# A change to a kernel

A Trainium2 kernel in Tile. Each change is traced through the code before it is run; then its result is given, and at the end why.

## The inputs

From the reference program:

~~~python
D_MODEL = 1024
BATCH = 1
SEQ = 256
DEPTH = 2
CHUNK = 64
N_A = DEPTH // 2
N_B = DEPTH - N_A
N_DENSE = (DEPTH + 1) // 2
N_MOE = DEPTH // 2
GMLP_CHUNK = 128
A_FFN = 6 * D_MODEL
A_HALF = A_FFN // 2
A_GROUPS = 8
A_GROUP_DIM = A_HALF // A_GROUPS
B_HEAD_DIM = 64
B_HEADS = D_MODEL // B_HEAD_DIM
Q_BLOCK = 128
D_FF = ((8 * D_MODEL // 3 + 255) // 256) * 256
N_EXPERTS = 8
TOP_K = 2
D_EXPERT = 7 * D_MODEL // 2
RMS_EPS = 1e-6
NEG_INF = -1e30
kernel_name = "yoco_gmlp_fox_moe_trunk"
_drawn_inputs = setup_inputs
def setup_inputs(seed: int = 0) -> dict:
    key = jax.random.key(seed)
    ks = jax.random.split(key, 24)
    def dense(k, shape, fan_in, s=1.0):
        return jax.random.normal(k, shape, jnp.float32) * (s * fan_in ** -0.5)
    def gain(k, shape):
        return 1.0 + 0.02 * jax.random.normal(k, shape, jnp.float32)
    return {
        "x": jax.random.normal(ks[0], (BATCH, SEQ, D_MODEL), jnp.float32),
        "a_norm_g": gain(ks[1], (N_A, D_MODEL)),
        "a_w_in": dense(ks[2], (N_A, D_MODEL, A_FFN), D_MODEL),
        "a_v_norm_g": gain(ks[3], (N_A, A_HALF)),
        "a_w_spatial": dense(ks[4], (N_A, A_GROUPS, GMLP_CHUNK, GMLP_CHUNK), GMLP_CHUNK, 0.5),
        "a_b_spatial": 1.0 + 0.1 * jax.random.normal(ks[5], (N_A, A_GROUPS, GMLP_CHUNK), jnp.float32),
        "a_w_out": dense(ks[6], (N_A, A_HALF, D_MODEL), A_HALF),
        "f_norm_g": gain(ks[7], (N_DENSE, D_MODEL)),
        "f_w_in": dense(ks[8], (N_DENSE, D_MODEL, 2 * D_FF), D_MODEL),
        "f_w_out": dense(ks[9], (N_DENSE, D_FF, D_MODEL), D_FF),
        "kv_norm_g": gain(ks[10], (D_MODEL,)),
        "kv_w": dense(ks[11], (D_MODEL, 2 * D_MODEL + B_HEADS), D_MODEL),
        "kv_b_f": 4.0 + 0.1 * jax.random.normal(ks[12], (B_HEADS,), jnp.float32),
        "k_norm_g": gain(ks[13], (B_HEAD_DIM,)),
        "b_norm_g": gain(ks[14], (N_B, D_MODEL)),
        "b_w_in": dense(ks[15], (N_B, D_MODEL, 2 * D_MODEL), D_MODEL),
        "q_norm_g": gain(ks[16], (N_B, B_HEAD_DIM)),
        "b_w_out": dense(ks[17], (N_B, D_MODEL, D_MODEL), D_MODEL),
        "m_norm_g": gain(ks[18], (N_MOE, D_MODEL)),
        "m_w_router": dense(ks[19], (N_MOE, D_MODEL, N_EXPERTS), D_MODEL),
        "m_w_in": dense(ks[20], (N_MOE, N_EXPERTS, D_MODEL, 2 * D_EXPERT), D_MODEL),
        "m_w_out": dense(ks[21], (N_MOE, N_EXPERTS, D_EXPERT, D_MODEL), D_EXPERT),
    }
def setup_inputs(seed=0):
    import zlib
    import numpy as np
    out = dict(_drawn_inputs(seed))
    spreads = {}
    factors = {'a_v_norm_g': 3.438,
     'kv_norm_g': 8.0,
     'kv_b_f': 3.807,
     'k_norm_g': 5.066,
     'b_norm_g': 4.507,
     'q_norm_g': 8.0,
     'm_norm_g': 2.68}
    for name, (base, spread) in spreads.items():
        noise = np.random.default_rng([zlib.crc32(name.encode()), seed]).standard_normal(out[name].shape)
        drawn = base * np.exp(spread * noise) if base else spread * noise
        out[name] = __import__('jax').numpy.asarray(drawn.astype(out[name].dtype))
    for name, factor in factors.items():
        out[name] = (out[name] * factor).astype(out[name].dtype)
    return out
~~~

## The kernel

This version passes the check below. Parts that the changes do not touch are left out, as marked.

~~~python
from contextlib import ExitStack
import numpy as np
import concourse.bacc as bacc
import concourse.bass as bass
import concourse.tile as tile
from concourse import mybir
from concourse._compat import with_exitstack
from concourse.bass_utils import run_bass_kernel_spmd
from concourse.masks import make_identity
F32 = mybir.dt.float32
F32R = mybir.dt.float32r
BF16 = mybir.dt.bfloat16
I32 = mybir.dt.int32
U32 = mybir.dt.uint32
AF = mybir.ActivationFunctionType
ALU = mybir.AluOpType
AX = mybir.AxisListType
P = 128
D = 1024
KT = D // P
T = 256
TT = T // P
A_HALF = 3072
GD = 384
NG = 8
D_FF = 2816
NF = D_FF // 256
NH = 16
HD = 64
NE = 8
D_EXP = 3584
NJ = D_EXP // 256
EPS = 1e-6
FAR = 1e30
HE = HD + 2
BIG = TT * NH * HE
UNIT = 2048
HALF = 1024
N_BIG = 14
N_PARTS = 6
MAGIC = float(0x5F3759DF)
class Stream:
    def __init__(self, nc, big, parts_pool, units, depth):
        self.nc, self.big, self.pool, self.units = nc, big, parts_pool, units
        self.raw, self.parts = [], []
        self.low = nc.vector
        self.next = self.col = 0
        self.set_depth(depth)
    def set_depth(self, depth):
        self.depth = depth
        self.fill()
    def fill(self):
        while len(self.raw) < self.depth and self.next < len(self.units):
            u = self.units[self.next]
            self.next += 1
            if callable(u):
                u()
                continue
            f = u.shape[1]
            t = self.big.tile([P, BIG], F32, name="w_raw", tag="big")
            self.nc.sync.dma_start(t[:, :f], u)
            self.raw.append((t, f))
    def split(self):
        rest = self.split_high()
        return bool(rest and rest())
    def split_high(self):
        if not self.raw:
            return None
        t, f = self.raw[0]
        n = f if f <= HALF else f // 2
        src = t[:, self.col : self.col + n]
        hi = self.pool.tile([P, HALF], F32R, name="w_hi", tag="hi")
        lo = self.pool.tile([P, HALF], F32R, name="w_lo", tag="lo")
        self.nc.scalar.copy(hi[:, :n], src)
        self.parts.append((hi[:, :n], lo[:, :n]))
        self.col += n
        done = self.col == f
        if done:
            self.raw.pop(0)
            self.col = 0
        def rest(low=None, fill=True):
            (low or self.low).tensor_sub(lo[:, :n], src, hi[:, :n].bitcast(F32))
            if done and fill:
                self.fill()
            return True
        return rest
    def ahead(self, held=0, limit=N_PARTS):
        while len(self.parts) < min(N_PARTS - held, limit) and self.split():
            pass
    def take(self, held=0, limit=N_PARTS):
        self.ahead(held + 1 if self.parts else held, limit)
        return self.parts.pop(0)
    def take_one(self):
        if not self.parts:
            self.split()
        return self.parts.pop(0)
def phase(nc, pool, size):
    nc.gpsimd.memset(pool.tile([P, size // 4], F32, name="phase"), 0.0)
@with_exitstack
def trunk(ctx: ExitStack, tc: tile.TileContext, a, out):
    nc = tc.nc
    ctx.enter_context(tc.manual_schedule())
    PS = bass.MemoryType.PSUM
    const = ctx.enter_context(tc.tile_pool(name="const", bufs=1))
    bigp = ctx.enter_context(tc.tile_pool(name="bigp", bufs=N_BIG))
    parts_pool = ctx.enter_context(tc.tile_pool(name="parts", bufs=N_PARTS))
    gains = ctx.enter_context(tc.tile_pool(name="gains", bufs=1))
    small = ctx.enter_context(tc.tile_pool(name="small", bufs=2))
    pads = ctx.enter_context(tc.tile_pool(name="pads", bufs=1))
    phase(nc, pads, 64)
    xnp = ctx.enter_context(tc.tile_pool(name="xnp", bufs=4))
    ps_mm = ctx.enter_context(tc.tile_pool(name="psmm", bufs=2, space=PS))
    ps_aux = ctx.enter_context(tc.tile_pool(name="psaux", bufs=2, space=PS))
    ps_acc = ctx.enter_context(tc.tile_pool(name="psacc", bufs=4, space=PS))
    def mm_bank():
        return ps_mm.tile([P, 512], F32, name="mm", tag="mm")
    def aux_bank():
        return ps_aux.tile([P, 512], F32, name="aux", tag="aux")
    def acc_bank():
        return ps_acc.tile([P, 512], F32, name="acc", tag="acc")
    def big(dt, name):
        return bigp.tile([P, BIG], dt, name=name, tag="big")
    def bigT(dt, name):
        return big(dt, name)[:, :UNIT].rearrange("p (k n) -> p k n", k=KT)
    def bigN(dt, name):
        return big(dt, name)[:, :UNIT].rearrange("p (t d) -> p t d", t=TT)
    def tok(t):
        return slice(t * P, (t + 1) * P)
    def mm3(o, x, w, start, stop):
        nc.tensor.matmul(o, x[0], w[0], start=start, stop=False)
        nc.tensor.matmul(o, x[0], w[1], start=False, stop=False)
        nc.tensor.matmul(o, x[1], w[0], start=False, stop=stop)
    side = []
    def pop_side(n=1):
        for _ in range(n):
            if side:
                side.pop(0)()
    gain = {}
    def gain_tile():
        return gains.tile([P, D], F32, name="gain", tag="gain")
    def load_gain(name, eng=nc.sync):
        g = gain_tile()
        eng.dma_start(g, a[name].partition_broadcast(P))
        gain[name] = g
    h = const.tile([P, TT, D], F32, name="h")
    g_a = const.tile([P, KT], F32, name="g_a")
# ... lines 147 to 151 left out
    pa = ga.enter_context(tc.tile_pool(name="pa", bufs=1))
    pb = ga.enter_context(tc.tile_pool(name="pb", bufs=2))
    def load_group(g):
        def go():
            gvs[g] = pb.tile([P, GD], F32, name="gv", tag="gv", bufs=1)
            nc.sync.dma_start(gvs[g], a["a_gv"][g * GD : (g + 1) * GD].partition_broadcast(P))
            wsps[g] = pb.tile([P, P], F32, name="wsp", tag="wsp", bufs=1)
            nc.sync.dma_start(wsps[g], a["a_sp"][g])
        return go
# ... lines 161 to 184 left out
    def moe_units(dense_first):
        r = []
        for s in range(NE * NJ):
            e, j = divmod(s, NJ)
            r += [a["m_in"][e, j, 0], a["m_in"][e, j, 1]]
            if dense_first and s == 2:
                r += [a["m_out"][0, 0]]
            if s > (1 if dense_first else 0):
                r += [a["m_out"][(s - 1) // NJ, (s - 1) % NJ]]
        last = a["m_out"][NE - 1, NJ - 1]
        r += [last[:, :HALF], last[:, HALF:]]
        return r
    units += moe_units(True)
    ws = Stream(nc, bigp, parts_pool, units, 6)
    iota_e = const.tile([P, NE], F32, name="iota_e")
    number = const.tile([P, TT], F32, name="number")
    ssh = const.tile([P, TT], F32, name="ssh")
    spare = const.tile([P, 1], F32, name="spare")
    ident = const.tile([P, P], F32, name="ident")
    make_identity(nc, ident)
    wr = const.tile([P, KT * NE], F32, name="wr")
    wr2 = const.tile([P, KT, 2 * NE], F32R, name="wr2")
    iota_1 = const.tile([P, T], F32, name="iota_1")
    for t, pattern, base, step in (
        (iota_e, [[1, NE]], 0, 0), (iota_1, [[1, T]], 1, 0), (number, [[P, TT]], 1, 1)
    ):
        nc.gpsimd.iota(t, pattern, base=base, channel_multiplier=step, allow_small_or_imprecise_dtypes=True)
    strict = const.tile([P, P], BF16, name="strict")
    ones = const.tile([P, P], BF16, name="ones")
    nc.gpsimd.memset(strict, 1.0)
    nc.gpsimd.memset(ones, 1.0)
    nc.gpsimd.affine_select(strict, strict, [[1, P]], ALU.is_gt, 0.0, base=0, channel_multiplier=-1)
    def router_weights():
        nc.gpsimd.dma_start(wr, a["wr"])
        wr3 = wr.rearrange("p (k n) -> p k n", k=KT)
        nc.scalar.copy(wr2[:, :, :NE], wr3)
        nc.vector.tensor_sub(wr2[:, :, NE:], wr3, wr2[:, :, :NE].bitcast(F32))
    def rsqrt(y, ss, scale, steps=False):
        n = ss.shape[1]
        v = small.tile([P, n], F32, name="rs_v", tag=f"v{n}")
        t = small.tile([P, n], F32, name="rs_t", tag=f"t{n}")
        todo = [
            lambda: nc.vector.tensor_scalar(v, ss, scale, EPS, ALU.mult, ALU.add),
            lambda: nc.vector.tensor_scalar(y.bitcast(I32), v.bitcast(I32), -0.5, MAGIC, ALU.mult, ALU.add),
            lambda: nc.vector.tensor_scalar(v, v, -0.5, None, op0=ALU.mult),
        ]
        def square_(c):
            nc.vector.scalar_tensor_tensor(t[:, c], y[:, c], v[:, c], y[:, c], ALU.mult, ALU.mult)
        def newton(c):
            nc.vector.scalar_tensor_tensor(y[:, c], t[:, c], 1.5, y[:, c], ALU.add, ALU.mult)
        for _ in range(3):
# ... lines 236 to 248 left out
    def square(t, room=None):
        sq = xn_tile() if room is None else room
        nc.scalar.activation(sq, h[:, t, :], AF.Square, accum_out=ssh[:, t : t + 1])
    def times_gain(xn, t, b, g):
        cs = slice(b * 512, (b + 1) * 512)
        nc.vector.tensor_mul(xn[:, cs], h[:, t, cs], g[:, cs])
    def xn_tile():
        return xnp.tile([P, D], F32, name="xn", tag="xn")
    def normed(t, r, g):
        xn = xn_tile()
        nc.vector.scalar_tensor_tensor(xn, h[:, t, :], r[:, t : t + 1], g, ALU.mult, ALU.mult)
        return xn
    def to_T_half(xn, t, x, b):
        pt = aux_bank().rearrange("p (k n) -> p k n", k=4)
        for k in range(4):
            nc.tensor.transpose(pt[:, k], xn[:, (4 * b + k) * P : (4 * b + k + 1) * P], ident)
        oh = x[0][:, 4 * b : 4 * b + 4, tok(t)]
        ol = x[1][:, 4 * b : 4 * b + 4, tok(t)]
        nc.scalar.copy(oh, pt)
        nc.vector.tensor_sub(ol, pt, oh.bitcast(F32))
    def to_T(xn, t, x):
        for b in range(2):
            to_T_half(xn, t, x, b)
    def pairT(name):
        return bigT(F32R, name + "h"), bigT(F32R, name + "l")
    def at(x, k, t):
        return x[0][:, k, tok(t)], x[1][:, k, tok(t)]
    def cols(w, c0, c1):
        return w[0][:, c0:c1], w[1][:, c0:c1]
    def natural(bank, x, n, evac, mid=None):
        ps = [bank() for _ in range(TT)]
        for q in range(4):
            w = ws.take()
            for t in range(TT):
                for k2 in range(2):
                    k = 2 * q + k2
                    mm3(ps[t][:, :n], at(x, k, t), cols(w, k2 * n, (k2 + 1) * n), k == 0, k == KT - 1)
            if mid is not None and q == 1:
                mid()
            pop_side()
        ws.ahead(1)
        for t in range(TT):
            evac(t, ps[t][:, :n])
    def some_k(ps, x, n, w, t, k0, k1):
        for k in range(k0, k1):
            if k // 2 == len(w):
                w.append(ws.take_one())
            c = k % 2 * n
            mm3(ps[t][:, :n], at(x, k, t), cols(w[k // 2], c, c + n), k == 0, k == KT - 1)
    def natural_first(bank, x, n, evac, halves):
        ps = [bank() for _ in range(TT)]
        w = []
        some_k(ps, x, n, w, 0, 0, 4)
        halves[0]()
        ws.split()
        some_k(ps, x, n, w, 0, 4, 8)
        halves[1]()
        ws.ahead(4)
        some_k(ps, x, n, w, 1, 0, 8)
        ws.ahead(1)
        for t in range(TT):
            evac(t, ps[t][:, :n])
    def last_out(part, w, acc, g, x, also=None):
        xn = [xn_tile() for _ in range(TT)]
        def add(t, b):
            hs = h[:, t, b * 512 : (b + 1) * 512]
            nc.vector.tensor_add(hs, hs, acc[t][b])
            times_gain(xn[t], t, b, g)
# ... lines 317 to 332 left out
    def idle():
        for _ in range(5):
            nc.tensor.matmul(nothing, zeros[:, :P], zeros, start=True, stop=True)
# ... lines 336 to 347 left out
        def hi(b):
            nc.scalar.copy(x[0][:, ks[b], tok(t)], xg[:, ks[b]])
        def lo(b, eng):
            eng.tensor_sub(x[1][:, ks[b], tok(t)], xg[:, ks[b]], x[0][:, ks[b], tok(t)].bitcast(F32))
# ... lines 352 to 362 left out
    bs = pa.tile([P, NG], F32, name="bs")
    nc.gpsimd.dma_start(bs, a["a_bs"])
    vbig = [big(F32, "v") for _ in range(4)]
    def vcol(t, c):
        o = ((c % 2) * TT + t) * GD
        return vbig[c // 2][:, o : o + GD]
    ssv = pa.tile([P, TT, NG], F32, name="ssv")
    rstd = None
    def norms():
        nonlocal rstd
        rstd = small.tile([P, TT], F32, name="rstd", tag="rstd")
        rsqrt(rstd, ssh, 1.0 / D)
    def warm(func):
        nc.scalar.activation(spare, spare, func)
    def evac_v(c):
        def go(t, ps):
            nc.scalar.activation(vcol(t, c), ps, AF.Gelu, scale=rstd[:, t : t + 1])
            junk = pb.tile([P, GD], F32, name="junk", tag="junk")
            nc.vector.scalar_tensor_tensor(
                junk, vcol(t, c), 1.0, vcol(t, c), ALU.mult, ALU.mult, accum_out=ssv[:, t, c : c + 1]
            )
        return go
    ps, w = [mm_bank() for _ in range(TT)], []
# ... lines 386 to 403 left out
    ss = pa.tile([P, TT], F32, name="ssum")
    rv = pa.tile([P, TT], F32, name="rv")
# ... lines 406 to 408 left out
    def out_a(g, k, w, t, bs=(0, 1)):
        for b in bs:
            mm3(acc[t][b], at(yT[g], k, t), cols(w, b * 512, (b + 1) * 512), g == 0 and k == 0, g == NG - 1 and k == 2)
    ready = {}
    def prepare(g):
# ... lines 414 to 417 left out
        todo = [(wsp, pb.tile([P, P], F32R, name="wsh", tag="wsh"), pb.tile([P, P], F32R, name="wsl", tag="wsl"))]
        v2 = big(F32R, "vs")
        for t in range(TT):
            vn = pb.tile([P, GD], F32, name="vn", tag="junk")
            nc.vector.scalar_tensor_tensor(vn, vcol(t, g), rv[:, t : t + 1], gv, ALU.mult, ALU.mult)
            todo.append((vn, *(v2[:, (2 * t + i) * GD : (2 * t + i + 1) * GD] for i in range(2))))
        for src, hi, _ in todo:
# ... lines 425 to 431 left out
    def gated(g):
        ut, sp = [], []
        def evac(t, ps):
            u = pb.tile([P, GD], F32, name="u", tag="u")
            nc.scalar.activation(u, ps, AF.Gelu, scale=rstd[:, t : t + 1])
            ut.append(u)
# ... lines 438 to 445 left out
    def transposed_a(g, ys):
        y2 = big(F32R, "y")[:, : 6 * T].rearrange("p (i k n) -> p i k n", i=2, k=3)
        yT[g] = y2[:, 0], y2[:, 1]
        for t in range(TT):
            pt = aux_bank()[:, : 3 * P].rearrange("p (k n) -> p k n", k=3)
            for k in range(3):
                nc.tensor.transpose(pt[:, k], ys[t][:, k * P : (k + 1) * P], ident)
            oh, ol = (y[:, :, tok(t)] for y in yT[g])
            nc.scalar.copy(oh, pt)
            nc.vector.tensor_sub(ol, pt, oh.bitcast(F32))
# ... lines 456 to 471 left out
    halves, _ = last_out(lambda k, w, t, b: out_a(NG - 1, k, w, t, (b,)), w, acc, gain["f_g"], x)
# ... lines 473 to 476 left out
    pb = gf.enter_context(tc.tile_pool(name="fb", bufs=2))
    def swiglu_gate(pool, ps, r, s=None):
        if s is None:
            s = pool.tile([P, 256], F32, name="silu", tag="silu", bufs=1)
        g = pool.tile([P, 256], F32, name="glu", tag="glu")
        nc.scalar.activation(s, ps[:, 0:256], AF.Silu, scale=r)
        nc.vector.scalar_tensor_tensor(g, ps[:, 256:512], r, s, ALU.mult, ALU.mult)
        return g
    gT = {}
    def out_f(c, k, w, t, bs=(0, 1)):
        for b in bs:
            mm3(acc[t][b], at(gT[c], k, t), cols(w, b * 512, (b + 1) * 512), c == 0 and k == 0, c == NF - 1 and k == 1)
    def transposed_f(c, gs):
        gT[c] = (
            pb.tile([P, 2, T], F32R, name="gh", tag="gh"),
            pb.tile([P, 2, T], F32R, name="gl", tag="gl"),
        )
        pt = aux_bank().rearrange("p (k n) -> p k n", k=2)
        for t in range(TT):
            for k in range(2):
                nc.tensor.transpose(pt[:, k, tok(t)], gs[t][:, k * P : (k + 1) * P], ident)
        nc.scalar.copy(gT[c][0], pt)
        nc.vector.tensor_sub(gT[c][1], pt, gT[c][0].bitcast(F32))
    prev = []
    for c in range(NF):
        cur = []
        def evac(t, ps):
            cur.append(swiglu_gate(pb, ps, rstd[:, t : t + 1]))
        if c == 0:
            warm(AF.Silu)
            natural_first(acc_bank, x, 512, evac, [halves[0], lambda: [halves[1](), square(0), square(1), norms()]])
        else:
            natural(mm_bank, x, 512, evac, lambda: transposed_f(c - 1, prev))
            if c == 1:
                acc = [[acc_bank() for _ in range(2)] for _ in range(TT)]
            for k in range(2):
                w = ws.take()
                for t in range(TT):
                    out_f(c - 1, k, w, t)
                if k == 0 and c == NF - 1:
                    transposed_f(c, cur)
        prev = cur
        if c == NF - 3:
            ws.set_depth(4)
    w = {k: ws.take(held=k) for k in range(2)}
    ws.ahead(3)
    x = pairT("xkv")
    halves, _ = last_out(lambda k, w, t, b: out_f(NF - 1, k, w, t, (b,)), w, acc, gain["kv_g"], x)
# ... lines 525 to 527 left out
    pa = gb.enter_context(tc.tile_pool(name="ba", bufs=1))
    pb = gb.enter_context(tc.tile_pool(name="bb", bufs=2))
    p3 = gb.enter_context(tc.tile_pool(name="bc", bufs=3))
    gk = pa.tile([P, HD], F32, name="gk")
    gq = pa.tile([P, HD], F32, name="gq")
    bf = pa.tile([P, NH], F32, name="bf")
    phase(nc, pa, 64)
    wf = pa.tile([P, KT * NH], F32, name="wf")
    nc.gpsimd.dma_start(wf, a["wf"])
    nc.gpsimd.dma_start(gk, a["k_g"].partition_broadcast(P))
    nc.gpsimd.dma_start(gq, a["q_g"].partition_broadcast(P))
    nc.gpsimd.dma_start(bf, a["b_f"].partition_broadcast(P))
    u01 = pa.tile([P, TT, T], F32, name="u01")
    nc.gpsimd.memset(u01, 1.0)
    for t in range(TT):
        nc.gpsimd.affine_select(
            u01[:, t, :], u01[:, t, :], [[1, T]], ALU.is_ge, 0.0, base=-t * P, channel_multiplier=-1
        )
    mask = pa.tile([P, 3 * P], F32, name="mask")
    nc.gpsimd.memset(mask, 0.0)
    for c in (0, 2):
        m = mask[:, c * P : (c + 1) * P]
        nc.gpsimd.affine_select(m, m, [[-1, P]], ALU.is_ge, FAR, base=0, channel_multiplier=1)
    wfh = pa.tile([P, KT, NH], F32R, name="wfh")
    wfl = pa.tile([P, KT, NH], F32R, name="wfl")
    def into(dst, c, scaled):
        def go(t, ps):
            o = dst(t, c)
            ps = ps.rearrange("p (h d) -> p h d", d=HD)
            if scaled:
                nc.scalar.activation(o, ps, AF.Copy, scale=rstd[:, t : t + 1])
            else:
                nc.scalar.copy(o, ps)
        return go
    def head_norm(x, gain_, name):
        ss = pa.tile([P, TT * NH], F32, name=name + "ss")
        r = pa.tile([P, TT * NH], F32, name=name + "r")
        shape = [P, NH, HD]
        def heads(t):
            return x[:, t, :, 0:HD]
        def squares(t):
            sq = xnp.tile([P, D], F32, name="hsq", tag="xn").rearrange("p (h d) -> p h d", d=HD)
            nc.scalar.activation(sq, heads(t), AF.Square)
            nc.vector.tensor_reduce(ss[:, t * NH : (t + 1) * NH], sq, AX.X, ALU.add)
        def by_rstd(t):
            rt = r[:, t * NH : (t + 1) * NH]
            nc.vector.tensor_mul(heads(t), heads(t), rt[:, :, None].to_broadcast(shape))
        def by_gain(t):
            nc.vector.tensor_mul(heads(t), heads(t), gain_[:, None, :].to_broadcast(shape))
        return (
            [lambda t=t: squares(t) for t in range(TT)]
            + [lambda: rsqrt(r, ss, 1.0 / HD)]
            + [lambda t=t: by_rstd(t) for t in range(TT)]
            + [lambda t=t: by_gain(t) for t in range(TT)]
        )
    def heads(name):
        return big(F32, name).rearrange("p (t h d) -> p t h d", t=TT, d=HE)
    def part_of(x):
        return lambda t, c: x[:, t, 8 * c : 8 * c + 8, 0:HD]
    def heads_T(x, xT, hd, bank=aux_bank):
        pt = bank().rearrange("p (k n) -> p k n", k=2)
        for k in range(2):
            for t in range(TT):
                nc.tensor.transpose(pt[:HE, k, tok(t)], x[:, t, hd + k, :], ident)
        i = hd % KT
        nc.scalar.copy(xT[hd // KT][:HE, i : i + 2, :], pt[:HE])
    kn = heads("kn")
    natural_first(mm_bank, x, 512, into(part_of(kn), 0, True), [halves[0], lambda: [halves[1](), square(0), square(1), norms()]])
    xb = pairT("xb")
    xns = {}
    def b_norm(t):
        xns[t] = normed(t, rstd, gain["b_g"])
    fT = pa.tile([NH, T], F32, name="fT")
    def forget():
        wf3 = wf.rearrange("p (k n) -> p k n", k=KT)
        router_weights()
        nc.scalar.copy(wfh, wf3)
        nc.vector.tensor_sub(wfl, wf3, wfh.bitcast(F32))
        nc.vector.tensor_scalar(gq, gq, -(HD**-0.5), None, op0=ALU.mult)
    def forget_mm():
        pf = aux_bank()[:NH, :T]
        for k in range(KT):
            mm3(pf, (wfh[:, k], wfl[:, k]), (x[0][:, k], x[1][:, k]), k == 0, k == KT - 1)
        nc.vector.tensor_copy(fT, pf)
    def sm(name):
        return pa.tile([P, TT, NH], F32, name=name)
    z, e1, s1, s2, q1, lf = sm("z"), sm("e1"), sm("s1"), sm("s2"), sm("q1"), sm("lf")
    def forget_z():
        pz = aux_bank()[:, : TT * NH].rearrange("p (t n) -> p t n", t=TT)
        for t in range(TT):
            nc.tensor.transpose(pz[:, t], fT[:, tok(t)], ident[:NH, :NH])
            nc.vector.scalar_tensor_tensor(z[:, t], pz[:, t], rstd[:, t : t + 1], bf, ALU.mult, ALU.add)
        nc.vector.scalar_tensor_tensor(e1, z, -1.0, z, ALU.mult, ALU.max)
        nc.scalar.activation(e1, e1, AF.Exp, scale=-1.0)
    def forget_log():
        nc.vector.tensor_scalar(s1, e1, 2.0, None, op0=ALU.add)
        nc.vector.reciprocal(s1, s1)
        nc.vector.tensor_mul(s1, s1, e1)
        nc.vector.tensor_mul(s2, s1, s1)
        nc.vector.tensor_scalar(q1, s2, 1.0 / 15, None, op0=ALU.mult)
        for n in (13, 11, 9, 7, 5, 3):
            nc.vector.scalar_tensor_tensor(q1, q1, 1.0 / n, s2, ALU.add, ALU.mult)
        nc.vector.scalar_tensor_tensor(q1, q1, 1.0, s1, ALU.add, ALU.mult)
        nc.vector.tensor_scalar(z, z, 0.0, None, op0=ALU.min)
        nc.vector.scalar_tensor_tensor(lf, q1, -2.0, z, ALU.mult, ALU.add)
    def forget_sum():
        pc = aux_bank()[:, : TT * NH].rearrange("p (t n) -> p t n", t=TT)
        nc.tensor.matmul(pc[:, 0], u01[:, 0, 0:P], lf[:, 0], start=True, stop=True)
        for t in range(TT):
            nc.tensor.matmul(pc[:, 1], u01[:, t, P:T], lf[:, t], start=t == 0, stop=t == TT - 1)
        nc.vector.tensor_scalar(qn[:, :, :, HD], pc, -1.0, None, op0=ALU.mult)
        nc.vector.tensor_copy(kn[:, :, :, HD + 1], pc)
    def both(*fs):
        return lambda: [f() for f in fs]
    side += [
        lambda: b_norm(0),
        both(lambda: b_norm(1), lambda: to_T(xns[0], 0, xb)),
        both(lambda: to_T(xns[1], 1, xb), forget),
        forget_mm,
    ]
    natural(acc_bank, x, 512, into(part_of(kn), 1, True))
    side += head_norm(kn, gk, "k")
    side.insert(2, forget_z)
    side.insert(4, forget_log)
    load_gain("m_g")
    qn = heads("qn")
    nc.gpsimd.memset(qn[:, :, :, HD + 1], 1.0)
    nc.gpsimd.memset(kn[:, :, :, HD], 1.0)
    natural(mm_bank, xb, 512, into(part_of(qn), 0, False))
    side += [forget_sum]
    natural(acc_bank, xb, 512, into(part_of(qn), 1, False))
    ws.set_depth(3)
    kT = [bigT(F32, "kT") for _ in range(2)]
    qpieces = head_norm(qn, gq, "q")
    kpieces = [lambda i=i: heads_T(kn, kT, i) for i in range(0, NH, 2)]
    side += [both(q, *kpieces[i : i + 2]) for q, i in zip(qpieces[:4], range(0, 8, 2))] + qpieces[4:]
    vn = bigN(F32, "vn")
    v_into = [
        into(lambda t, c: vn[:, t, c * 512 : (c + 1) * 512].rearrange("p (h d) -> p h d", d=HD), c, True)
        for c in range(2)
    ]
    natural(mm_bank, x, 512, v_into[0])
    gateT = bigT(F32, "gateT")
    qT = [bigT(F32, "qT") for _ in range(2)]
    todo = list(range(0, NH, 2))
    for db in range(KT):
        w = ws.take()
        pg = acc_bank()[:, :T]
        for k in range(KT):
            mm3(pg, cols(w, k * P, (k + 1) * P), (xb[0][:, k], xb[1][:, k]), k == 0, k == KT - 1)
        nc.scalar.activation(gateT[:, db, :], pg, AF.Sigmoid)
        if side:
            pop_side()
        else:
            heads_T(qn, qT, todo.pop(0))
    warm(AF.Exp)
    og = (bigT(F32R, "ogh"), bigT(F32R, "ogl"))
    ws.set_depth(4)
    work = big(F32, "work")
    def ring(i):
        return work[:, i * 3 * P : (i + 1) * 3 * P]
    blocks = ((0, slice(0, P)), (1, slice(P, 3 * P)))
    def scores(hd):
        ps = aux_bank()[:, : 3 * P]
        q, k = (x[hd // KT][:HE, hd % KT] for x in (qT, kT))
        for t, cs in blocks:
            nc.tensor.matmul(ps[:, cs], q[:, tok(t)], k[:, : (t + 1) * P], start=True, stop=True)
        return ps
    def exps(hd, ps):
        pr = ring(hd % 3)
        mx = p3.tile([P, 2], F32, name="mx", tag="mx")
        dn = p3.tile([P, 2], F32, name="dn", tag="dn")
        for t, cs in blocks:
            nc.vector.tensor_tensor_reduce(
                out=pr[:, cs], in0=ps[:, cs], in1=mask[:, cs], scale=1.0, scalar=FAR,
                op0=ALU.add, op1=ALU.min, accum_out=mx[:, t : t + 1],
            )
        for t, cs in blocks:
            nc.scalar.activation(
                pr[:, cs], pr[:, cs], AF.Exp, bias=mx[:, t : t + 1], scale=-1.0, accum_out=dn[:, t : t + 1]
            )
        return pr, dn
    def probs(pr, dn):
        nc.vector.reciprocal(dn, dn)
        for t, cs in blocks:
            nc.vector.tensor_scalar(pr[:, cs], pr[:, cs], dn[:, t : t + 1], None, op0=ALU.mult)
    def probs_T(hd, pr):
        pt = mm_bank()[:, : 3 * P]
        for c in range(3):
            nc.tensor.transpose(pt[:, c * P : (c + 1) * P], pr[:, c * P : (c + 1) * P], ident)
        pT = ring(3 + hd % 2)
        nc.scalar.copy(pT, pt)
        return pT
    def values(i, po):
        pT = [pTs.pop(2 * i + r) for r in range(2)]
        for t, cs in ((0, slice(0, T)), (1, slice(T, 3 * P))):
            for r in range(2):
                hs = slice((2 * i + r) * HD, (2 * i + r + 1) * HD)
                o = po[r * HD : (r + 1) * HD, t * P : T]
                nc.tensor.matmul(o, vn[:, t, hs], pT[r][:, cs], start=t == 0, stop=t == 1, skip_group_check=True)
    def gated_values(i, po):
        o1 = pb.tile([P, T], F32, name="o1", tag="o1")
        nc.vector.tensor_mul(o1, po[:, :T], gateT[:, i, :])
        nc.gpsimd.tensor_copy(og[0][:, i, :], o1)
        nc.gpsimd.tensor_sub(og[1][:, i, :], o1, og[0][:, i, :].bitcast(F32))
    prs, pTs = {}, {}
    def attend(st):
        if st < NH:
            ps = scores(st)
        pair = 0 <= st - 3 < NH and st % 2 == 0
        if pair:
            po = acc_bank() if st < NH - 1 else aux_bank()
            values((st - 3) // 2, po)
        if 0 <= st - 2 < NH:
            pTs[st - 2] = probs_T(st - 2, prs.pop(st - 2)[0])
        if st < NH:
            prs[st] = exps(st, ps)
        if 0 <= st - 1 < NH:
            probs(*prs[st - 1])
        if pair:
            gated_values((st - 3) // 2, po)
    def last_values():
        ps = [acc_bank() for _ in range(TT)]
        for q in range(4):
            w = ws.take()
            for t in range(TT):
                for k2 in range(2):
                    k = 2 * q + k2
                    mm3(ps[t], at(x, k, t), cols(w, k2 * 512, (k2 + 1) * 512), k == 0, k == KT - 1)
                    if k == KT - 1:
                        v_into[1](t, ps[t])
                    yield
    ws.low = nc.gpsimd
    pieces = last_values()
    for st in range(NH - 1):
        attend(st)
        for _ in range(2 if st < 5 else 1):
            next(pieces, None)
        if todo:
            heads_T(qn, qT, todo.pop(0), acc_bank)
    acc = [[acc_bank() for _ in range(2)] for _ in range(TT)]
    def out_b(k, w, t, bs=(0, 1)):
        for b in bs:
            mm3(acc[t][b], at(og, k, t), cols(w, b * 512, (b + 1) * 512), k == 0, k == KT - 1)
    N_LAST = 3
    for k in range(KT - N_LAST):
        if k < 4:
            attend(NH - 1 + k)
        if k == 3:
            ws.low = nc.vector
            ws.set_depth(10)
        w = ws.take()
        for t in range(TT):
            out_b(k, w, t)
    w = {k: ws.take(held=k - KT + N_LAST) for k in range(KT - N_LAST, KT)}
    ws.ahead(N_LAST)
    xr = pairT("xr")
    xns = {}
    dram = ctx.enter_context(tc.tile_pool(name="dram", bufs=1, space=bass.MemoryType.DRAM))
    x_rows = dram.tile([T, D], F32, name="x_rows")
    def parts_of(xn, t):
        nc.gpsimd.dma_start(x_rows[tok(t), :], xn)
        hi = xnp.tile([P, D], F32R, name="xnh", tag="xn")
        square(t, hi)
        nc.scalar.copy(hi, xn)
        pool, tag = (gains, "gain") if t else (xnp, "xn")
        lo = pool.tile([P, D], F32R, name="xnl", tag=tag)
        nc.vector.tensor_sub(lo, xn, hi.bitcast(F32))
        xns[t] = hi, lo
    _, xn1 = last_out(lambda k, w, t, b: out_b(k, w, t, (b,)), w, acc, gain["m_g"], xr, parts_of)
    gb.close()
    ws.set_depth(11)
    pa = ctx.enter_context(tc.tile_pool(name="ma", bufs=1))
    pb = ctx.enter_context(tc.tile_pool(name="mb", bufs=2))
    phase(nc, pa, 32)
    gate = pa.tile([P, TT, NE], F32, name="gate")
    o1 = pa.tile([P, TT, NE], F32, name="o1m")
    chosen = pa.tile([P, TT, NE], BF16, name="chosen")
    slot = pa.tile([P, TT, NE], F32, name="slot")
    info = pa.tile([P, TT, NE, 6], F32R, name="info")
    most = pa.tile([P, 1], I32, name="most")
    l2 = pa.tile([P, TT, 2, NE], F32, name="l2")
    lg = pa.tile([P, TT, NE], F32, name="rlg")
    top = pa.tile([P, TT, 8], F32, name="top")
    idx = pa.tile([P, TT, 8], U32, name="idx")
    idf = pa.tile([P, TT, 8], F32, name="idf")
    ex = pa.tile([P, TT], F32, name="ex")
    p1 = pa.tile([P, TT], F32, name="p1")
    p2 = pa.tile([P, TT], F32, name="p2")
    mostf = pa.tile([P, 1], F32, name="mostf")
    rm = pa.tile([P, TT], F32, name="rm")
    rms = pa.tile([P, TT, 2], F32R, name="rms")
    r0 = pa.tile([P, 2], F32, name="r0")
    s2 = pa.tile([P, TT, 2], F32, name="s2")
    at_row = pa.tile([P, TT, 2], F32, name="at_row")
    fit = pa.tile([P, TT, 2], F32, name="fit")
    nil = pa.tile([P, 8], F32, name="nil")
    o1s = pa.tile([P, TT, NE], F32, name="o1s")
    place = [pa.tile([P, TT, 2], I32, name=f"place{i}") for i in range(2)]
# ... lines 827 to 830 left out
    def chunk0(t, k0, k1):
        some_k(ps0, xr, 512, w, t, k0, k1)
    root = rsqrt(rm, ssh, 1.0 / D, steps=True)
    def pop_root(n):
        for _ in range(min(n, len(root))):
            root.pop(0)()
# ... lines 837 to 847 left out
    lT = pb.tile([P, T], F32, name="lT", tag="put")[: 2 * NE]
# ... lines 849 to 904 left out
    LAST = NE - 1
    def places(base):
        zero = LAST * P
        sel, room, row = s2, fit, at_row
# ... lines 909 to 919 left out
    def experts(ws, base, before):
        rows_of = dram.tile([LAST * P + 1, D], F32, name=f"rows_of{base}")
        nc.gpsimd.dma_start(rows_of[LAST * P : LAST * P + 1, :].rearrange("o (p f) -> (o p) f", p=P), nil)
        got = {}
        slots = iota_1[:, base : base + P]
        pick, xgs, slot_gate, put, ys, ym, first = {}, {}, {}, {}, {}, {}, {}
        token, xr_, xes = {}, {}, {}
        def choose(p):
            pick[p] = pb.tile([P, TT, 2, P], F32R, name="pick", tag="pick", bufs=1)
            for t in range(TT):
                for r in range(2):
                    e = 2 * p + r
                    nc.vector.tensor_scalar(pick[p][:, t, r], slots, slot[:, t, e : e + 1], None, op0=ALU.is_equal)
        def gather(p, k, bank=aux_bank):
            if p not in xgs:
                xgs[p] = pairT("xg")
# ... lines 936 to 947 left out
        def choose_one(e):
            pick[e // 2] = pb.tile([P, TT, 2, P], F32R, name="pick", tag="pick", bufs=1)
            for t in range(TT):
                nc.vector.tensor_scalar(
                    pick[e // 2][:, t, e % 2], slots, slot[:, t, e : e + 1], None, op0=ALU.is_equal
                )
        def fetch_x(e):
            xr_[e] = big(F32, "xrow")
            nc.gpsimd.indirect_dma_start(
                out=xr_[e][:, :D],
                out_offset=None,
                in_=x_rows[:, :],
                in_offset=bass.IndirectOffsetOnAxis(ap=token[e], axis=0),
            )
        def turn_x(e, b):
            if b == 0:
                x2 = big(F32R, "xe")[:, :UNIT].rearrange("p (i k n) -> p i k n", i=2, k=KT)
                xes[e] = x2[:, 0], x2[:, 1]
            pt = aux_bank().rearrange("p (k n) -> p k n", k=4)
            for k in range(4):
                nc.tensor.transpose(pt[:, k], xr_[e][:, (4 * b + k) * P : (4 * b + k + 1) * P], ident)
            gh, gl = (g[:, 4 * b : 4 * b + 4] for g in xes[e])
            nc.scalar.copy(gh, pt)
            nc.vector.tensor_sub(gl, pt, gh.bitcast(F32))
        def slot_info(e):
# ... lines 973 to 975 left out
            si = pb.tile([P, 6], F32, name="si", tag="si")
            slot_gate[e] = pb.tile([P, 2], F32, name="sg", tag="sg")
            nc.vector.tensor_copy(si, ps)
            nc.vector.tensor_add(slot_gate[e], si[:, 0:2], si[:, 2:4])
            if e >= 2:
                token[e] = pb.tile([P, 1], I32, name="token", tag="token")
                nc.vector.tensor_scalar(token[e], si[:, 4:5], -1.0, 0.0, ALU.add, ALU.max)
            if e == LAST:
                put[e] = pb.tile([P, T], F32R, name="put", tag="put")
                nc.vector.tensor_scalar(put[e], iota_1, si[:, 4:5], None, op0=ALU.is_equal)
        def slot_rms():
            ps = aux_bank()[:, :2]
            for t in range(TT):
                nc.tensor.matmul(ps, pick[0][:, t, 0], rms[:, t], start=t == 0, stop=t == TT - 1)
            slot_gate[0] = r0
            nc.vector.tensor_reduce(slot_gate[0][:, 1:2], ps, AX.X, ALU.add)
        def in_parts(pt):
            gh = pb.tile([P, 2, P], F32R, name="mgh", tag="mgh")
            gl = pb.tile([P, 2, P], F32R, name="mgl", tag="mgl")
            nc.scalar.copy(gh, pt)
            nc.vector.tensor_sub(gl, pt, gh.bitcast(F32))
            return gh, gl
        def transposed_m(g):
            pt = aux_bank()[:, : 2 * P].rearrange("p (k n) -> p k n", k=2)
            for k in range(2):
                nc.tensor.transpose(pt[:, k], g[:, k * P : (k + 1) * P], ident)
            return in_parts(pt)
        def weighted(e, acc, b):
            r = slot_gate[e][:, 0:1]
            if b == 0:
                ym[e] = big(F32R, "ym")
            yh, yl = (ym[e][:, i * 512 : (i + 1) * 512] for i in (b, 2 + b))
            nc.scalar.activation(yh, acc[b], AF.Copy, scale=r)
            nc.vector.scalar_tensor_tensor(yl, acc[b], r, yh.bitcast(F32), ALU.mult, ALU.subtract)
            ys[e, b] = yh, yl
        def stored(e, b, acc):
            cs = slice(b * 512, (b + 1) * 512)
            if b == 0:
                ym[e] = big(F32, "yr")
            nc.scalar.activation(ym[e][:, cs], acc[b], AF.Copy, scale=slot_gate[e][:, 0:1])
            nc.scalar.dma_start(rows_of[e * P : (e + 1) * P, cs], ym[e][:, cs])
        def fetch(t, i):
            if i == 0:
                got[t] = big(F32, "got")
            nc.gpsimd.indirect_dma_start(
                out=got[t][:, i * D : (i + 1) * D],
                out_offset=None,
                in_=rows_of[:, :],
                in_offset=bass.IndirectOffsetOnAxis(ap=place[base // P][:, t, i : i + 1], axis=0),
            )
        def add_got(t, i):
            nc.vector.tensor_add(h[:, t, :], h[:, t, :], got[t][:, i * D : (i + 1) * D])
        def scatter(e, b, t, final):
            cs = slice(b * 512, (b + 1) * 512)
            ps = mm_bank() if final and b else aux_bank()
            for i, y in enumerate(ys[e, b]):
                nc.tensor.matmul(ps, put[e][:, tok(t)], y, start=i == 0, stop=i == 1)
            nc.vector.tensor_add(h[:, t, cs], h[:, t, cs], ps)
            if final:
                nc.sync.dma_start(out[tok(t), cs], h[:, t, cs])
        def leave(e, acc, final):
            if not final:
                r = [lambda b=b: stored(e, b, acc) for b in range(2)]
                if e == LAST - 1:
                    ti = [(t, i) for t in range(TT) for i in range(2)]
                    r += [lambda t=t, i=i: fetch(t, i) for t, i in ti]
                    r += [lambda: None] * 8
                    r += [lambda t=t, i=i: add_got(t, i) for t, i in ti]
                return r
            return [lambda b=b: weighted(e, acc, b) for b in range(2)] + [
                lambda b=b, t=t: scatter(e, b, t, final) for b in range(2) for t in range(TT)
            ]
        def out_m(e, j, acc, g):
            last = j == NJ - 1
            w = [ws.take(held=1 if k == 1 and last else 0) if last else None for k in range(2)]
            order = [(k, b) for b in range(2) for k in range(2)] if last else [(k, b) for k in range(2) for b in range(2)]
            for k, b in order:
                if w[k] is None:
                    w[k] = ws.take()
                mm3(acc[b], (g[0][:, k], g[1][:, k]), cols(w[k], b * 512, (b + 1) * 512), j == 0 and k == 0, last and k == 1)
                if b == 1 and not last:
                    pop_side()
        def first_g():
            room = xnp.tile([P, D], F32R, name="g0", tag="xn")
            gs = [swiglu_gate(pb, ps0[t], rm[:, t : t + 1], pb.tile([P, T], F32, name="silu2", tag="put")) for t in range(TT)]
            for t in range(TT):
                first[t] = [room[:, (2 * t + i) * 256 : (2 * t + i + 1) * 256] for i in range(2)]
                nc.scalar.copy(first[t][0], gs[t])
            for t in range(TT):
                nc.vector.tensor_sub(first[t][1], gs[t], first[t][0].bitcast(F32))
        def first_rows():
            pt = aux_bank().rearrange("p (k n) -> p k n", k=2)
            for k in range(2):
                for t in range(TT):
                    rhs = pick[0][:, t].rearrange("p r n -> p (r n)")
                    for i in range(2):
                        lhs = first[t][i][:, k * P : (k + 1) * P]
                        nc.tensor.matmul(pt[:, k], lhs, rhs, start=t + i == 0, stop=t + i == 2)
            return in_parts(pt[:, :, :P])
# ... lines 1075 to 1144 left out
def kernel(**inputs):
    arrays = layouts(inputs)
    nc = bacc.Bacc("TRN2", target_bir_lowering=False, num_devices=1)
    aps = {}
    for name, x in arrays.items():
        aps[name] = nc.dram_tensor("in_" + name, x.shape, mybir.dt.from_np(x.dtype), kind="ExternalInput").ap()
    out = nc.dram_tensor("out", (T, D), F32, kind="ExternalOutput").ap()
    with tile.TileContext(nc) as tc:
        trunk(tc, aps, out)
    r = run_bass_kernel_spmd(nc, [{"in_" + n: x for n, x in arrays.items()}], core_ids=[0])
    return r.results[0]["out"].reshape(1, T, D)
# ... lines 1156 to 1158 left out
    def k_chunks(w, nc_, n):
        w = w.reshape(2, 4, P, nc_, n).transpose(3, 0, 2, 1, 4)
        return c(w).reshape(nc_, 2, P, 4 * n)
    def ab_chunks(w, f):
        n = f // 256
        w = w.reshape(2, 4, P, 2, n, 256).transpose(4, 0, 2, 1, 3, 5)
        return c(w).reshape(n, 2, P, 4 * 512)
    def rows(w, k):
        return c(w.reshape(-1, k, P, D).transpose(0, 2, 1, 3)).reshape(-1, P, k * D)
# ... lines 1168 to 1194 left out
~~~

## The check

Each version is built for the chip and then run in the instruction-level simulator with its race detector on. The run must end, and the outputs must be finite and agree with the reference within bounds. A version can fail by a data race, a semaphore race, a deadlock, NaN or inf, wrong values, a read of memory that it has not written, or a refusal by the build. The simulator fills memory that was never written with NaN and refuses most reads of bytes that still belong to an earlier tile. Tile gives a tile its slot at its first write; tiles of one tag take their slots in the order in which the code first writes them, while other ready work may be reordered; a deadlock over slots is found when the kernel is built.

## Change 1, to the kernel above

~~~diff
--- before.py
+++ after.py
@@ -32,9 +32,8 @@
 NJ = D_EXP // 256
 EPS = 1e-6
 FAR = 1e30
-HE = HD + 2
-BIG = TT * NH * HE
 UNIT = 2048
+BIG = UNIT
 HALF = 1024
 N_BIG = 14
 N_PARTS = 6
@@ -112,6 +111,7 @@
     ps_mm = ctx.enter_context(tc.tile_pool(name="psmm", bufs=2, space=PS))
     ps_aux = ctx.enter_context(tc.tile_pool(name="psaux", bufs=2, space=PS))
     ps_acc = ctx.enter_context(tc.tile_pool(name="psacc", bufs=4, space=PS))
+    dram = ctx.enter_context(tc.tile_pool(name="dram", bufs=1, space=bass.MemoryType.DRAM))
     def mm_bank():
         return ps_mm.tile([P, 512], F32, name="mm", tag="mm")
     def aux_bank():
@@ -543,11 +543,6 @@
         nc.gpsimd.affine_select(
             u01[:, t, :], u01[:, t, :], [[1, T]], ALU.is_ge, 0.0, base=-t * P, channel_multiplier=-1
         )
-    mask = pa.tile([P, 3 * P], F32, name="mask")
-    nc.gpsimd.memset(mask, 0.0)
-    for c in (0, 2):
-        m = mask[:, c * P : (c + 1) * P]
-        nc.gpsimd.affine_select(m, m, [[-1, P]], ALU.is_ge, FAR, base=0, channel_multiplier=1)
     wfh = pa.tile([P, KT, NH], F32R, name="wfh")
     wfl = pa.tile([P, KT, NH], F32R, name="wfl")
     def into(dst, c, scaled):
@@ -581,16 +576,16 @@
             + [lambda t=t: by_gain(t) for t in range(TT)]
         )
     def heads(name):
-        return big(F32, name).rearrange("p (t h d) -> p t h d", t=TT, d=HE)
+        return big(F32, name)[:, :UNIT].rearrange("p (t h d) -> p t h d", t=TT, d=HD)
     def part_of(x):
         return lambda t, c: x[:, t, 8 * c : 8 * c + 8, 0:HD]
-    def heads_T(x, xT, hd, bank=aux_bank):
-        pt = bank().rearrange("p (k n) -> p k n", k=2)
+    def heads_T(x, xT, hd):
+        pt = aux_bank().rearrange("p (k n) -> p k n", k=2)
         for k in range(2):
             for t in range(TT):
-                nc.tensor.transpose(pt[:HE, k, tok(t)], x[:, t, hd + k, :], ident)
-        i = hd % KT
-        nc.scalar.copy(xT[hd // KT][:HE, i : i + 2, :], pt[:HE])
+                two = x[:, t, hd + 2 * k : hd + 2 * k + 2, :].rearrange("p h d -> p (h d)")
+                nc.tensor.transpose(pt[:, k, tok(t)], two, ident)
+        nc.scalar.copy(xT[:, hd // 2 : hd // 2 + 2, :], pt)
     kn = heads("kn")
     natural_first(mm_bank, x, 512, into(part_of(kn), 0, True), [halves[0], lambda: [halves[1](), square(0), square(1), norms()]])
     xb = pairT("xb")
@@ -630,13 +625,30 @@
         nc.vector.scalar_tensor_tensor(q1, q1, 1.0, s1, ALU.add, ALU.mult)
         nc.vector.tensor_scalar(z, z, 0.0, None, op0=ALU.min)
         nc.vector.scalar_tensor_tensor(lf, q1, -2.0, z, ALU.mult, ALU.add)
+    cT = pa.tile([NH, T], F32, name="cT")
+    c_rows = dram.tile([NH, T], F32, name="c_rows")
+    decay = []
     def forget_sum():
-        pc = aux_bank()[:, : TT * NH].rearrange("p (t n) -> p t n", t=TT)
-        nc.tensor.matmul(pc[:, 0], u01[:, 0, 0:P], lf[:, 0], start=True, stop=True)
-        for t in range(TT):
-            nc.tensor.matmul(pc[:, 1], u01[:, t, P:T], lf[:, t], start=t == 0, stop=t == TT - 1)
-        nc.vector.tensor_scalar(qn[:, :, :, HD], pc, -1.0, None, op0=ALU.mult)
-        nc.vector.tensor_copy(kn[:, :, :, HD + 1], pc)
+        pc = aux_bank()[:NH, :T]
+        nc.tensor.matmul(pc, lf[:, 0], u01[:, 0, :], start=True, stop=False)
+        nc.tensor.matmul(pc[:, P:T], lf[:, 1], u01[:, 1, P:T], start=False, stop=True)
+        nc.vector.tensor_copy(cT, pc)
+        nc.gpsimd.dma_start(c_rows, cT)
+    def spread_decay():
+        for i in range(2):
+            d = big(F32, "decay")
+            nc.gpsimd.dma_start(d[:, :UNIT], c_rows[8 * i : 8 * i + 8, :].rearrange("h t -> (h t)").partition_broadcast(P))
+            decay.append(d[:, :UNIT].rearrange("p (h t) -> p h t", h=8))
+        for d in decay:
+            later = d[:, :, P:T]
+            nc.gpsimd.affine_select(later, later, [[0, 8], [-1, P]], ALU.is_ge, FAR, base=0, channel_multiplier=1)
+    firsts = {}
+    def first_block(hd):
+        if hd < NH:
+            firsts[hd] = p3.tile([P, P], F32, name="m0", tag="m0")
+            nc.gpsimd.affine_select(
+                firsts[hd], decay[hd // 8][:, hd % 8, 0:P], [[-1, P]], ALU.is_ge, FAR, base=0, channel_multiplier=1
+            )
     def both(*fs):
         return lambda: [f() for f in fs]
     side += [
@@ -651,16 +663,13 @@
     side.insert(4, forget_log)
     load_gain("m_g")
     qn = heads("qn")
-    nc.gpsimd.memset(qn[:, :, :, HD + 1], 1.0)
-    nc.gpsimd.memset(kn[:, :, :, HD], 1.0)
     natural(mm_bank, xb, 512, into(part_of(qn), 0, False))
-    side += [forget_sum]
+    side += [forget_sum, spread_decay]
     natural(acc_bank, xb, 512, into(part_of(qn), 1, False))
     ws.set_depth(3)
-    kT = [bigT(F32, "kT") for _ in range(2)]
+    kT = bigT(F32, "kT")
     qpieces = head_norm(qn, gq, "q")
-    kpieces = [lambda i=i: heads_T(kn, kT, i) for i in range(0, NH, 2)]
-    side += [both(q, *kpieces[i : i + 2]) for q, i in zip(qpieces[:4], range(0, 8, 2))] + qpieces[4:]
+    side += [both(q, lambda i=i: heads_T(kn, kT, i)) for q, i in zip(qpieces[:4], range(0, NH, 4))] + qpieces[4:]
     vn = bigN(F32, "vn")
     v_into = [
         into(lambda t, c: vn[:, t, c * 512 : (c + 1) * 512].rearrange("p (h d) -> p h d", d=HD), c, True)
@@ -668,8 +677,8 @@
     ]
     natural(mm_bank, x, 512, v_into[0])
     gateT = bigT(F32, "gateT")
-    qT = [bigT(F32, "qT") for _ in range(2)]
-    todo = list(range(0, NH, 2))
+    qT = bigT(F32, "qT")
+    todo = list(range(0, NH, 4))
     for db in range(KT):
         w = ws.take()
         pg = acc_bank()[:, :T]
@@ -678,30 +687,34 @@
         nc.scalar.activation(gateT[:, db, :], pg, AF.Sigmoid)
         if side:
             pop_side()
-        else:
+        elif todo:
             heads_T(qn, qT, todo.pop(0))
     warm(AF.Exp)
+    for hd in range(2):
+        first_block(hd)
     og = (bigT(F32R, "ogh"), bigT(F32R, "ogl"))
     ws.set_depth(4)
     work = big(F32, "work")
     def ring(i):
         return work[:, i * 3 * P : (i + 1) * 3 * P]
     blocks = ((0, slice(0, P)), (1, slice(P, 3 * P)))
-    def scores(hd):
-        ps = aux_bank()[:, : 3 * P]
-        q, k = (x[hd // KT][:HE, hd % KT] for x in (qT, kT))
+    def scores(i):
+        ps = [aux_bank()[:, : 3 * P] for _ in range(2)]
         for t, cs in blocks:
-            nc.tensor.matmul(ps[:, cs], q[:, tok(t)], k[:, : (t + 1) * P], start=True, stop=True)
+            for r in range(2):
+                rs = slice(r * HD, (r + 1) * HD)
+                nc.tensor.matmul(ps[r][:, cs], qT[rs, i, tok(t)], kT[rs, i, : (t + 1) * P], start=True, stop=True)
         return ps
     def exps(hd, ps):
         pr = ring(hd % 3)
         mx = p3.tile([P, 2], F32, name="mx", tag="mx")
         dn = p3.tile([P, 2], F32, name="dn", tag="dn")
-        for t, cs in blocks:
+        for (t, cs), bias in zip(blocks, (firsts.pop(hd), decay[hd // 8][:, hd % 8, :])):
             nc.vector.tensor_tensor_reduce(
-                out=pr[:, cs], in0=ps[:, cs], in1=mask[:, cs], scale=1.0, scalar=FAR,
+                out=pr[:, cs], in0=ps[:, cs], in1=bias, scale=1.0, scalar=FAR,
                 op0=ALU.add, op1=ALU.min, accum_out=mx[:, t : t + 1],
             )
+        first_block(hd + 2)
         for t, cs in blocks:
             nc.scalar.activation(
                 pr[:, cs], pr[:, cs], AF.Exp, bias=mx[:, t : t + 1], scale=-1.0, accum_out=dn[:, t : t + 1]
@@ -730,10 +743,10 @@
         nc.vector.tensor_mul(o1, po[:, :T], gateT[:, i, :])
         nc.gpsimd.tensor_copy(og[0][:, i, :], o1)
         nc.gpsimd.tensor_sub(og[1][:, i, :], o1, og[0][:, i, :].bitcast(F32))
-    prs, pTs = {}, {}
+    prs, pTs, pss = {}, {}, {}
     def attend(st):
-        if st < NH:
-            ps = scores(st)
+        if st < NH and st % 2 == 0:
+            pss[st], pss[st + 1] = scores(st // 2)
         pair = 0 <= st - 3 < NH and st % 2 == 0
         if pair:
             po = acc_bank() if st < NH - 1 else aux_bank()
@@ -741,7 +754,7 @@
         if 0 <= st - 2 < NH:
             pTs[st - 2] = probs_T(st - 2, prs.pop(st - 2)[0])
         if st < NH:
-            prs[st] = exps(st, ps)
+            prs[st] = exps(st, pss.pop(st))
         if 0 <= st - 1 < NH:
             probs(*prs[st - 1])
         if pair:
@@ -763,8 +776,6 @@
         attend(st)
         for _ in range(2 if st < 5 else 1):
             next(pieces, None)
-        if todo:
-            heads_T(qn, qT, todo.pop(0), acc_bank)
     acc = [[acc_bank() for _ in range(2)] for _ in range(TT)]
     def out_b(k, w, t, bs=(0, 1)):
         for b in bs:
@@ -783,7 +794,6 @@
     ws.ahead(N_LAST)
     xr = pairT("xr")
     xns = {}
-    dram = ctx.enter_context(tc.tile_pool(name="dram", bufs=1, space=bass.MemoryType.DRAM))
     x_rows = dram.tile([T, D], F32, name="x_rows")
     def parts_of(xn, t):
         nc.gpsimd.dma_start(x_rows[tok(t), :], xn)
~~~

### Trace

1. The hunks in order.
 - `BIG` falls from 2·16·66 = 2112 to 2048 columns, and `HE` goes.
 - `dram` is opened earlier, and its later opening is removed.
 - `mask` leaves pool `pa`.
 - `heads` gives 64-wide heads. `heads_T` transposes two heads at once into 128 partitions and writes `xT[:, hd // 2 : hd // 2 + 2, :]`.
 - `forget_sum` now makes `[NH, T]` in an aux bank, then `cT`, then `c_rows` in DRAM. `spread_decay` makes two `big` tiles, and `first_block` makes tag `m0` tiles.
 - The memsets of the two extra columns go, and `side` gains `spread_decay`.
 - `kT` and `qT` become one tile each, `todo` becomes `range(0, NH, 4)`, and the `db` loop uses `elif todo`.
 - `scores` works on head pairs in two aux banks. `exps` takes its bias from `firsts` and `decay`.
 - The attention loop loses `if todo: heads_T(qn, qT, todo.pop(0), acc_bank)`.

2. Does anything need more than 2048 columns of a big tile? `ring(4)` ends at 5·384 = 1920. `v2` ends at 4·384 = 1536, and `y2` at 6·256 = 1536. `bigT`, `bigN` and the pairs use `UNIT`. The raw widths come from `layouts`, partly left out; the printed `k_chunks` and `ab_chunks` give at most 4·512 = 2048. Space shrinks by 14·256 = 3584 bytes and by the 1536-byte mask, and grows by 3·512 for `m0` and 1024 for `cT`. No shortage follows.

3. Is the algebra kept? Before, the product was -qk - c_q + c_k, and the exponent used `scale=-1.0` with the row minimum as bias. The term c_q is constant along a row, so the softmax is unchanged without it. The new bias is c_k, with FAR where p - j < 0. For t = 1 the slice is 256 keys wide with the diagonal mask only on `P:T`; for t = 0 `first_block` masks `0:P`, which `spread_decay` left unmasked. This matches the old mask blocks 0 and 2.

4. Is `forget_sum` right? The first product is `lf[:, 0]` against `u01[:, 0, :]`, 256 columns, with `start=True`. The second adds `lf[:, 1]` on `P:T`. u01[s, 1, P + t] is 1 for t >= s, so the prefix sum holds. Columns `0:P` never see a matmul with `stop=True`. The Trainium skill's PSUM page says that `last_mm` has no observable effect, so the values stand. Whether the group check objects is not shown; `values` uses the same narrowing with `skip_group_check=True`, while this pair does not. That stays a small risk of its own.

5. Who writes the decay before it is read? `cT` is copied from PSUM by the vector engine and sent by `nc.gpsimd.dma_start(c_rows, cT)`. The broadcast reads tile `c_rows`, so Tile orders the DRAM write before the read. The later `affine_select` works in place on the same tile, and `exps` reads it afterwards. The DMAs touch only SBUF and DRAM, and the GpSimd selects only SBUF, so the operands are legal.

6. Do the paired scores fit PSUM? At even `st`, two aux banks are taken. `exps(st)` and `exps(st + 1)` free them before `scores` at `st + 2`. The two row halves, at start partitions 0 and 64, write different banks, so the collision between different row tiles in one bank, which the Trainium skill's PSUM page describes, does not arise. `po` is an acc bank until `st` = 15.

7. Do the 14 big slots suffice? At the first `gateT` write: x 2, xb 2, kn, qn, kT, decay 2, vn, gateT make 11, and 3 raw tiles make 14. `kn` ends with its last `heads_T` before `qT` is first written, so that stays at 14. At `st` = 4: x 2, kT, qT, decay 2, vn, gateT, work, 4 raw and og 2 make 15. The passing code counts one more there, since it has two kT, two qT, no decay and a still-needed `qn`, so 15 is no new peak. The excess is a wait: `og`'s second tile needs a slot that the remaining `last_values` pieces release with x, and those use weight parts split ahead of time (`N_PARTS` = 6). No new cycle shows.

8. Is every chunk of `qT` still written, now that a drain of `todo` is gone? Run the queue. `head_norm` returns 2 + 1 + 2 + 2 = 7 pieces. The first four side entries are consumed by the four pops of the natural for `kn`'s second half. Then k's 7 plus `forget_z` and `forget_log` make 9.
 - `natural(mm_bank, xb, ...)` pops 4, leaving 5. `forget_sum` and `spread_decay` make 7.
 - `natural(acc_bank, xb, ...)` pops 4, leaving `by_gain(1)`, `forget_sum` and `spread_decay`.
 - The q pieces add 4 combined entries and 3 others, making 10.
 - `natural(mm_bank, x, 512, v_into[0])` pops 4, leaving 6.

9. The `db` loop has KT = 8 trips. Trips 0 to 5 take `if side: pop_side()`. Trip 6 runs `heads_T(qn, qT, 0)`, writing `qT[:, 0:2]`. Trip 7 runs `heads_T(qn, qT, 4)`, writing `qT[:, 2:4]`. `todo` still holds 8 and 12.

10. Does any later line take those two? All lines from there to the end of the attention loop are printed. The old loop had `if todo: heads_T(...)` after each `attend`, and it needed it: before, side left 5 entries, so 3 of 8 transposes ran in the `db` loop and 5 in the attention loop. The change deletes that call, and no other line pops this `todo`. An earlier leftover in `side` could only make the shortage larger. Hence `qT[:, 4:8, :]` is never written.

11. Who reads it? At `st` = 8, `scores(4)` issues matmuls on `qT[rs, 4, tok(t)]`. The tile's slot served other big tiles before, so those columns hold bytes of an earlier tile, never written under `qT`. Trips `st` = 0, 2, 4 and 6 read chunks 0 to 3, which are written. `kT` is complete: its four calls, i = 0, 4, 8 and 12, are attached to side entries popped by `db` = 2.

12. `first_block`: heads 0 and 1 before the loop, then `hd + 2` after each pop of `firsts`. Three slots of `m0` cover the at most two live tiles, so nothing is added here.

13. Forecast. The missing transposes are certain on every schedule: the read at `st` = 8 meets columns that no line wrote. The unclosed group of step 4 is only possible. The expected first failure is the simulator's refusal of the `qT` read.

Verdict before the run: it reads memory that it has not written, or goes out of bounds (chance of passing: 3 in 100).

### Result

The version deadlocked.

~~~text
DeadlockException: Deadlock detected!
Tile ogl_4523 (needed by I-4666, InstTensorTensor from kernel.py::745) is waiting for a slot of tag 'big' of pool 'bigp' (bufs=14); all of that tag's slots are held by decay_4173, decay_4175, gateT_4216, kT_4117, ogh_4522, qT_4217, vn_4120, w_raw_4410, w_raw_4479, w_raw_4524, w_raw_4602, work_4526, xkvh_3580, xkvl_3581.
Tile aux_4762 (needed by I-4764, InstMatmult from kernel.py::706) is waiting for a slot of tag 'aux' (without tag= or offset=, a tile's tag is its name) of pool 'psaux' (bufs=2); all of that tag's slots are held by aux_4699, aux_4761.
If the tiles on a line above must be live at the same time, raise bufs= for their tag or give some of them another tag.
  line 1162, in kernel: with tile.TileContext(nc) as tc:
~~~

## Trying a fix

The big line lists 14 holders: 2 x, 2 decay, kT, qT, vn, gateT, work, ogh and 4 `w_raw`. `ogl_4523` is the fifteenth. Its write, I-4666 in `gated_values(0)`, stalls GpSimd, so `first_block(7)` behind it never runs. `exps(7)` then keeps aux_4699, and `scores(4)` cannot get aux_4762. The last `last_values` pieces, which would free x, come after that. The change put `first_block` on the stalled queue and took both aux banks per pair, so step 7's wait became a cycle. A repair must lower the attention peak to 14. The fourth raw tile is only prefetch. Steps 8 to 10 also hold: chunks 8 and 12 of `todo` need a drain, chunk 8 before `scores(4)`.

~~~diff
--- before.py
+++ after.py
@@ -690,9 +690,10 @@
         elif todo:
             heads_T(qn, qT, todo.pop(0))
+    while todo:
+        heads_T(qn, qT, todo.pop(0))
     warm(AF.Exp)
     for hd in range(2):
         first_block(hd)
     og = (bigT(F32R, "ogh"), bigT(F32R, "ogl"))
-    ws.set_depth(4)
     work = big(F32, "work")
     def ring(i):
~~~

Depth stays 3, so 9 lasting tiles, 3 raw and 2 og make exactly 14; a refill waits only for a raw tile whose splits precede it. GpSimd then reaches every `first_block`. The drain writes `qT[:, 4:8, :]` and ends `qn` before attention, using aux banks that are free by then. There is no spare slot, and the narrower closing matmul in `forget_sum` remains unproven before the group check, so some risk stays. Chance of passing: 82 in 100.

The patched version passed the check.

The run confirms that the deletion and the drain pass together; neither was tested alone, and the patched version was not run on a chip. The patch cures the fault for the check and gives up the fourth prefetched raw tile during attention. "A repair must lower the attention peak to 14" is too strong: the first kernel passed with a higher count. Raising the depth again after x's last piece is another, untried place.

## Why change 1 failed

Under `tc.manual_schedule()`, a write that waits for a slot is harmless only while some slot of its tag comes free for it without depending on work queued behind it; the rule follows from slots being taken at first write and from each engine issuing its instructions in the order written. Before the change two things protected the `og` writes: the first `kT` and `qT` tiles died after head 7, and `exps` read a constant `mask`, with no Pool work. One merged tile each now lives to head 15.

On a chip. The build stops while the instructions are being ordered, so no program exists and nothing reaches a chip.

The trace in hindsight. Step 7 went wrong. Its counts, 15 slots and one more in the passing code, hold, but they do not support "No new cycle shows". It assumed that the pieces reach x's release and never followed the queues. The printed code showed `first_block(hd + 2)` on `nc.gpsimd` behind the `og` writes, piece 16 at `st` = 10, and the old `kT[0]` and `qT[0]` dying after head 7.

Step 6's "`exps(st)` and `exps(st + 1)` free them" fails at `st` = 6 for the same reason. Step 12 checked only `m0` slots, not the neighbours on Pool.

Steps 8 to 11 found a second fault in the code: `qT[:, 4:8]` is never written. The build stopped before a run could show it, so step 13's "The expected first failure is the simulator's refusal of the `qT` read" was false. The patched version drains `todo` before attention. It leaves step 4's matmul pair as it was, so that doubt did not come true in this check.

To carry over. When a change merges tiles that died at different times, or puts new work on the engine that a slot-waiting write blocks, find for each waiting write an instruction that frees a slot for it, and check that this instruction does not depend, directly or through other engines and tiles, on work queued behind the waiter. A slot count no higher than in the passing code does not show this.
